# A change to a kernel

A Trainium2 kernel in raw Bass. Each change is traced through the code before it is run; then its result is given, and at the end why.

## The inputs

From the reference program:

~~~python
D_MODEL = 1024
BATCH = 1
SEQ = 512
DEPTH = 1
DEC_BATCH = 1
DEC_SEQ = 512
PAST_LEN = 128
GRID_W = 64
HA = 4
DK_A = 128
DV_A = 128
CONV_K = 5
CHUNK = 64
HB = 8
DH_B = 64
WIN_ROWS = 8
WIN_COLS = 16
N_EXPERTS = 16
EC_FACTOR = 2
D_EXPERT = 2048
RMS_EPS = 1e-6
N_MOD = 6
A_QKV_W = HA * DK_A * 2 + HA * DV_A
A_Z_W = HA * DV_A
A_W = HA * DV_A
B_W = HB * DH_B
IN_WIDTHS = (A_QKV_W, A_Z_W, 2 * HA, 2 * HA, B_W, B_W, B_W, D_MODEL, D_MODEL)
IN_WIDTH = sum(IN_WIDTHS)
kernel_name = "hybrid_deltanet_natten_ec_moe_encoder"
_drawn_inputs = setup_inputs
def setup_inputs(seed: int = 0) -> dict:
    key = jax.random.key(seed)
    ks = jax.random.split(key, 24)
    nrm = lambda k, shp, s: jax.random.normal(k, shp, jnp.float32) * s
    dt = jnp.exp(jax.random.uniform(ks[10], (DEPTH, 2, HA), jnp.float32,
                                    minval=float(np.log(1e-3)), maxval=float(np.log(1e-1))))
    return {
        "x_prompt": nrm(ks[0], (BATCH, SEQ, D_MODEL), 1.0),
        "x_sample": nrm(ks[1], (DEC_BATCH, DEC_SEQ, D_MODEL), 1.0),
        "c_prompt": nrm(ks[2], (BATCH, D_MODEL), 1.0),
        "c_sample": nrm(ks[3], (DEC_BATCH, D_MODEL), 1.0),
        "w_ada": nrm(ks[4], (DEPTH, D_MODEL, N_MOD * D_MODEL), D_MODEL ** -0.5),
        "b_ada": nrm(ks[5], (DEPTH, N_MOD * D_MODEL), 0.02),
        "norm1_g": 1.0 + nrm(ks[6], (DEPTH, D_MODEL), 0.02),
        "w_in": nrm(ks[7], (DEPTH, D_MODEL, IN_WIDTH), D_MODEL ** -0.5),
        "conv_w": nrm(ks[8], (DEPTH, CONV_K, A_QKV_W), CONV_K ** -0.5),
        "a_log": jnp.log(jax.random.uniform(ks[9], (DEPTH, 2, HA), jnp.float32, minval=1.0, maxval=16.0)),
        "dt_bias": dt + jnp.log(-jnp.expm1(-dt)),
        "gn_w": 1.0 + nrm(ks[11], (DEPTH, DV_A), 0.02),
        "rpb": nrm(ks[12], (DEPTH, HB, 2 * WIN_ROWS - 1, 2 * WIN_COLS - 1), 0.02),
        "w_oa": nrm(ks[13], (DEPTH, A_W, D_MODEL), A_W ** -0.5),
        "w_ob": nrm(ks[14], (DEPTH, B_W, D_MODEL), B_W ** -0.5),
        "w_out": nrm(ks[15], (DEPTH, D_MODEL, D_MODEL), D_MODEL ** -0.5),
        "norm2_g": 1.0 + nrm(ks[16], (DEPTH, D_MODEL), 0.02),
        "w_router": nrm(ks[17], (DEPTH, D_MODEL, N_EXPERTS), D_MODEL ** -0.5),
        "w_gate": nrm(ks[18], (DEPTH, N_EXPERTS, D_MODEL, D_EXPERT), D_MODEL ** -0.5),
        "w_up": nrm(ks[19], (DEPTH, N_EXPERTS, D_MODEL, D_EXPERT), D_MODEL ** -0.5),
        "w_down": nrm(ks[20], (DEPTH, N_EXPERTS, D_EXPERT, D_MODEL), D_EXPERT ** -0.5),
        "final_g": 1.0 + nrm(ks[21], (D_MODEL,), 0.02),
    }
def setup_inputs(seed=0):
    import zlib
    import numpy as np
    out = dict(_drawn_inputs(seed))
    spreads = {}
    factors = {'norm1_g': 3.298, 'gn_w': 4.468, 'rpb': 7.283, 'norm2_g': 2.814, 'final_g': 2.756}
    for name, (base, spread) in spreads.items():
        noise = np.random.default_rng([zlib.crc32(name.encode()), seed]).standard_normal(out[name].shape)
        drawn = base * np.exp(spread * noise) if base else spread * noise
        out[name] = __import__('jax').numpy.asarray(drawn.astype(out[name].dtype))
    for name, factor in factors.items():
        out[name] = (out[name] * factor).astype(out[name].dtype)
    return out
~~~

## The kernel

This version passes the check below. Parts that the changes do not touch are left out, as marked.

~~~python
from contextlib import ExitStack
import concourse.bass as bass
from concourse import mybir
F32 = mybir.dt.float32
F32R = mybir.dt.float32r
U32 = mybir.dt.uint32
ALU = mybir.AluOpType
ACT = mybir.ActivationFunctionType
AX_X = mybir.AxisListType.X
P = 128
D_MODEL = 1024
SEQ = 512
GROUPS = 2
TOK = GROUPS * SEQ
KD = D_MODEL // P
# ... lines 16 to 19 left out
HA = 4
# ... lines 21 to 23 left out
NCHUNK = SEQ // CHUNK
# ... lines 25 to 62 left out
    def __init__(self, eng, sem, before=0):
        self.eng, self.sem, self.before, self.n = eng, sem, before, 0
# ... lines 65 to 123 left out
PROJ_TILES = A_TILES + GATE_TILE
# ... lines 125 to 141 left out
def phase_front(nc, a, m, ps, conv_dram, early_dram, mod_dram, first):
    NU = PROJ_TILES * GROUPS
# ... lines 144 to 150 left out
    with ExitStack() as ctx:
# ... lines 152 to 256 left out
        for u in range(NU):
            if convolved(u // GROUPS):
                n_conv[u] = len(n_conv)
        with nc.Block() as block:
# ... lines 261 to 533 left out
            def _(act):
# ... lines 535 to 625 left out
                for u in range(NU):
# ... lines 627 to 635 left out
                finish(NU - 1)
            @block.vector
            def _(dve):
# ... lines 639 to 758 left out
                for u in range(NU):
# ... lines 760 to 796 left out
def phase_deltanet(nc, a, m, ps, conv_dram, early_dram, first):
    NU = HA * GROUPS
    LV = LEVELS - 1
    NC1 = NCHUNK - 1
    SPLIT = NCHUNK // 2
# ... lines 802 to 806 left out
    with ExitStack() as ctx:
# ... lines 808 to 909 left out
        with nc.Block() as block:
            @block.sync
            def _(sp):
                load_gate(sp, a, first, 0)
                for n in range(2, NU):
# ... lines 915 to 920 left out
                sp.wait_ge(tokv_ps, NU)
# ... lines 922 to 926 left out
            def _(pool):
                def times(dst, src, quantity, n, d):
                    return pool.tensor_tensor(dst[:, :, :], src[:, :, :], bcast(tab[:, quantity, tiles(n), head(n, d)], 2, P), ALU.mult)
                def make_kd(n):
                    pool.wait_ge(kn_done, n + 1)
                    for d in range(2):
                        if n >= 1:
                            pool.wait_ge(kv_ps[d], n * NC1)
# ... lines 935 to 972 left out
                for n in range(NU):
                    if n + 1 < NU:
# ... lines 975 to 978 left out
                    if n + 1 < NU:
# ... lines 980 to 983 left out
                make_ro(NU - 1)
            @block.tensor
            def _(pe):
# ... lines 987 to 1007 left out
                def out_turn(n):
                    pe.wait_ge(on_done, n + 1)
                    pe.wait_ge(kn_done, min(n + 3, NU))
                    turn(2, on, oT_ps)
# ... lines 1012 to 1139 left out
                def scan_ws(n, i):
                    for d in range(2):
                        t, half = place(chunks(d)[i])
                        pe.wait_ge(state_done[d], n * NC1 + i)
# ... lines 1144 to 1147 left out
                def scan_kv(n, i):
                    for d in range(2):
# ... lines 1150 to 1152 left out
                        else:
                            pe.wait_ge(vnew_done[d], n * NC1 + i)
                    if i < NC1:
# ... lines 1156 to 1161 left out
                                if turn_over == 1:
                                    mm.then_inc(kv_ps[d], 1)
                def out_states(n, tiles, begin):
                    if begin:
                        pe.wait_ge(qk_done, min(n + 2, NU))
                        if n >= 1:
                            pe.wait_ge(on_done, n)
                    for t in tiles:
                        for d in range(2):
                            for c in (2 * t, 2 * t + 1):
                                if chunks(d)[0] != c:
                                    half = place(c)[1]
                                    pe.matmul(ps[half, 3, t * P:(t + 1) * P], qeT[n % 2][d][:, t, half], state[d][:, chunks(d).index(c), :],
                                              start=begin and t == tiles[0] and d == 0, stop=False, skip_group_check=True)
                def out_chunks(n, tiles):
                    pe.wait_ge(vnew_done[0], (n + 1) * NC1)
                    pe.wait_ge(vnew_done[1], (n + 1) * NC1)
                    for t in tiles:
                        for d in range(2):
                            for half in HALVES:
                                mm = pe.matmul(ps[half, 3, t * P:(t + 1) * P], qkT[n % 2][half, d, t, :], vnew[d][half, t, :],
                                               start=False, stop=d == 1, skip_group_check=True)
                    return mm
                products = iter(range(GROUPS * 3 * KD))
                def gates(count):
                    for _ in range(count):
                        g, r = divmod(next(products), 3 * KD)
                        k, term = divmod(r, 3)
                        if g == 0 and r == 0:
                            pe.wait_ge(gdlo_done, 1)
                            pe.wait_ge(u_sb[0], NU)
                            pe.wait_ge(u_sb[1], NU)
                        w = (gd_hi, gd_hi, gd_lo)[term][:, k, :]
                        x = (m["hh"], m["hl"], m["hh"])[term][:, k, g * SEQ:(g + 1) * SEQ]
                        mm = pe.matmul(ps[:, g, :], w, x, start=(r == 0), stop=(r == 3 * KD - 1))
                        if r == 3 * KD - 1:
                            mm.then_inc(gd_ps, 1)
                tok_k(0)
                tok_q(0)
                rows(0)
                channels(0, 0)
                channels(0, 1)
                tok_v(0)
                gram(0, 0)
                x_turn(0)
                qe_turn(0, 0)
                qe_turn(0, 1)
                for n in range(NU):
                    more = n + 1 < NU
                    for lv in range(LV):
                        y(n, lv)
                        inv_turn(n, lv)
                        if n >= 1:
                            if SPLIT + lv < NCHUNK:
                                scan_ws(n - 1, SPLIT + lv)
                            if lv == 3:
                                out_states(n - 1, (1, 2), True)
                            if lv == 4:
                                out_chunks(n - 1, (1, 2))
                        if lv == 0:
                            gram(n, 1)
                        upd(n, lv)
                        if n >= 1:
                            if SPLIT + lv < NC1:
                                scan_kv(n - 1, SPLIT + lv)
                            if lv == 3:
                                out_states(n - 1, (0, 3), False)
                            if lv == 4:
                                out_chunks(n - 1, (0, 3)).then_inc(o_ps, 1)
                        if lv == 1:
                            qk_turn(n)
                        if lv == 2 and more:
                            rows(n + 1)
                        if lv == 4 and more:
                            tok_k(n + 1)
                    make_u(n)
                    make_w(n)
                    scan_kv(n, 0)
                    if more:
                        channels(n + 1, 0)
# ... lines 1242 to 1249 stand in the diff
                    if n >= 1:
                        out_turn(n - 1)
# ... lines 1252 to 1270 stand in the diff
                        tok_v(n + 1)
# ... lines 1272 to 1287 stand in the diff
                    act.wait_ge(diff_done, 2 * TPG * (n + 1))
                    act.activation(both(dec[:, :, :, :]), both(dec[:, :, :, :]), ACT.Exp, scale=-1.0).then_inc(dec_done, 1)
                def channels(n, i):
                    act.wait_ge(chn_ps, 2 * n + i + 1)
                    if n >= 1:
                        act.wait_ge(gram_ps, 2 * n)
                    act.activation((knT, qnT)[i][:, :, :], ps[:, i, :], ACT.Copy).then_inc(chn_sb, 1)
                def qe_turned(n, d):
                    act.wait_ge(qeT_ps, 2 * n + d + 1)
                    if n >= 2:
                        act.wait_ge(o_ps, n - 1)
                    act.activation(qeT[n % 2][d][:, :, :], ps[:, 4 + d, :], ACT.Copy).then_inc(qeT_sb, 1)
                def x_turned(n):
                    act.wait_ge(xturn_ps, n + 1)
                    if n >= 1:
                        act.wait_ge(y_ps, n * LV)
                    act.activation(both(xT[:, :, :, :]), ps[:, 3, :], ACT.Copy).then_inc(xturn_sb, 1)
                def qk_turned(n):
                    act.wait_ge(qkT_ps, n + 1)
                    if n >= 2:
                        act.wait_ge(o_ps, n - 1)
                    act.activation(both(qkT[n % 2][:, :, :, :]), ps[:, 2, :], ACT.Copy).then_inc(qkT_sb, 1)
                def inverse_turned(n, lv):
                    act.wait_ge(invT_ps, n * LV + lv + 1)
                    if lv == 0 and n >= 1:
                        act.wait_ge(w_ps, n)
                    if lv < LV - 1:
                        for d in range(2):
                            ins = act.activation(slots(invT, d, 0), crossed(4, 5, d), ACT.Copy)
                        ins.then_inc(invT_sb, 1)
                    else:
                        act.activation(invT[:, :, :, :], pair(4, 5), ACT.Copy).then_inc(invT_sb, 1)
                def squares(n):
                    act.wait_ge(o_ps, n + 1)
                    for t in range(TPG):
                        if n * TPG + t:
                            act.wait_ge(osq_done, n * TPG + t)
                        if n >= 1:
                            act.wait_ge(mso_done, n)
                        act.activation(junk[:, :], ps[:, 3, t * P:(t + 1) * P], ACT.Square, accum_out=ssqo[:, t:t + 1]).then_inc(osq_done, 1)
                def make_vb(n, d):
                    act.wait_ge(tokv_ps, n + 1)
                    if n >= 1:
                        act.wait_ge(u_ps[d], n)
                    for t in range(TPG):
                        tt = n % GROUPS * TPG + t
                        ins = act.activation(vb[d][:, t, :], ps[:, 2, t * P:(t + 1) * P], ACT.Copy,
                                             scale=tab[:, BETA, tt, head(n, d):head(n, d) + 1])
                    ins.then_inc(vb_done, 1)
                decay(0)
                channels(0, 0)
                channels(0, 1)
                x_turned(0)
                qe_turned(0, 0)
                qe_turned(0, 1)
                for n in range(NU):
                    more = n + 1 < NU
                    make_vb(n, 0)
                    for lv in range(LV):
                        inverse_turned(n, lv)
                        if lv == 0:
                            make_vb(n, 1)
                        if lv == 1:
                            qk_turned(n)
                    if more:
                        decay(n + 1)
                    else:
                        act.wait_ge(kd_done, 2 * NU)
                        act.wait_ge(gram_ps, 2 * NU)
                        act.wait_ge(first["wg_in"][0], 16)
                        act.activation(gd_hi[:, :, :], first["wg"][0], ACT.Copy).then_inc(gdhi_done, 1)
                    if n >= 1:
                        squares(n - 1)
                    if n == 0:
                        for i in range(4):
                            act.wait_ge(first["out_kept"][i], 16 * GROUPS * PROJ_TILES // 4)
                    act.wait_ge(w_ps, n + 1)
                    for i in range(2):
                        act.activation(wT[:, :, :, i, :].rearrange("p d t c -> p (d t) c"),
                                       ps[:, 4 + i, :].rearrange("p (k c) -> p k c", c=CHUNK), ACT.Copy).then_inc(w_sb, 1)
                    if more:
                        channels(n + 1, 0)
                        channels(n + 1, 1)
                        x_turned(n + 1)
                        qe_turned(n + 1, 0)
                        qe_turned(n + 1, 1)
                gates_v = early_dram[GATE_TILE * P:, :].rearrange("(j p) t -> j p t", p=P)
                def keep_gate(g):
                    act.wait_ge(gd_ps, g + 1)
                    if g == 0:
                        act.wait_ge(qeT_ps, 2 * NU)
# ... lines 1379 to 1386 stand in the diff
            def _(dve):
                def normalize(dst, b, src, n, done):
                    h = n // GROUPS
                    dve.tensor_tensor(dst[:, :, :], ps[:, src, :].rearrange("p (t c) -> p t c", t=TPG),
                                      bcast(rqk[:, h, b, tiles(n)], 2, P), ALU.mult).then_inc(done, 1)
                def make_kn(n):
                    dve.wait_ge(tokk_ps, n + 1)
                    if n >= 1:
                        dve.wait_ge(kd_done, 2 * n)
                        dve.wait_ge(kbe_done, 2 * n)
                        dve.wait_ge(chn_ps, 2 * n)
                    normalize(kn, 1, 2, n, kn_done)
                def make_qn(n):
                    dve.wait_ge(tokq_ps, n + 1)
                    if n >= 1:
                        dve.wait_ge(qe_done, 2 * n)
                        dve.wait_ge(chn_ps, 2 * n)
                    normalize(qn, 0, 3, n, qn_done)
                def differences(n, d):
                    dve.wait_ge(row_ps, n + 1)
                    if n >= 1:
                        dve.wait_ge(qkT_ps, n)
                    for t in range(TPG):
                        tt = n % GROUPS * TPG + t
                        lo = d * HW + t * CHUNK
                        dve.scalar_tensor_tensor(out=dec[:, d, t, :], in0=ps[:, 5 if n == 0 else 2, lo:lo + CHUNK],
                                                 scalar=tab[:, CUM, tt, head(n, d):head(n, d) + 1], in1=posmask[:, d, :],
                                                 op0=ALU.subtract, op1=ALU.add).then_inc(diff_done, 1)
                def make_x(n, d):
                    dve.wait_ge(gram_ps, 2 * n + 1)
                    dve.wait_ge(dec_done, n + 1)
                    if n >= 1:
                        dve.wait_ge(upd_ps, n * LV)
                    for t in range(TPG):
                        tt = n % GROUPS * TPG + t
                        ins = dve.scalar_tensor_tensor(out=xb[:, d, t, :], in0=ps[:, 4, t * CHUNK:(t + 1) * CHUNK],
                                                       scalar=tab[:, BETA, tt, head(n, d):head(n, d) + 1], in1=dec[:, d, t, :],
                                                       op0=ALU.mult, op1=ALU.mult)
                    ins.then_inc(x_done[d], 1)
                def make_qk(n):
                    dve.wait_ge(gram_ps, 2 * n + 2)
                    dve.wait_ge(x_done[1], n + 1)
                    ins = dve.tensor_tensor(dec[:, :, :, :].rearrange("p d t c -> p d (t c)"), bcast(ps[:, 3, 0:HW], 1, 2),
                                            dec[:, :, :, :].rearrange("p d t c -> p d (t c)"), ALU.mult)
                    ins.then_inc(qk_done, 1)
                def mean_square(n):
                    dve.wait_ge(osq_done, (n + 1) * TPG)
                    if n >= 1:
                        dve.wait_ge(ro_done, n)
                    dve.tensor_scalar(mso[:, :], ssqo[:, :], 1.0 / DK, EPS, ALU.mult, ALU.add).then_inc(mso_done, 1)
                def normed_out(n):
                    dve.wait_ge(ro_done, n + 1)
                    if n >= 1:
                        dve.wait_ge(oT_ps, n)
                    dve.tensor_tensor(on[:, :, :], ps[:, 3, :].rearrange("p (t c) -> p t c", t=TPG), bcast(ro[:, :], 2, P),
                                      ALU.mult).then_inc(on_done, 1)
                def gated_out(n):
                    h, g = divmod(n, GROUPS)
                    dve.wait_ge(oT_ps, n + 1)
                    dve.wait_ge(first["cz_in"][n % 2], 16 * (n // 2 + 1))
                    dve.scalar_tensor_tensor(out=m["oaT"][:, h, g * SEQ:(g + 1) * SEQ], in0=ps[:, 2, :],
                                             scalar=m["convT"][:, 60:61], in1=cz[:, n % 2, :],
                                             op0=ALU.mult, op1=ALU.mult).then_inc(oa_done, 1)
                def scan_vnew(n, i):
                    for d in range(2):
                        t, half = place(chunks(d)[i])
                        dve.wait_ge(ws_ps[d], n * NC1 + i)
                        dve.tensor_tensor(vnew[d][half, t, :], vnew[d][half, t, :], ps[half, 6 + d, 0:P],
                                          ALU.subtract).then_inc(vnew_done[d], 1)
                def scan_state(n, i):
                    for d in range(2):
                        c = chunks(d)[i]
                        dve.wait_ge(kv_ps[d], n * NC1 + i + 1)
                        kv = ps[:, 6 + d, P:2 * P]
                        if i == 0:
                            dve.tensor_copy(state[d][:, 1, :], kv).then_inc(state_done[d], 1)
                        else:
                            tt = n % GROUPS * TPG + c // 2
                            dve.scalar_tensor_tensor(out=state[d][:, i + 1, :], in0=state[d][:, i, :],
                                                     scalar=tab[:, ETOT + c % 2, tt, head(n, d):head(n, d) + 1], in1=kv,
# ... lines 1467 to 1494 left out
                for n in range(NU):
                    more = n + 1 < NU
                    for lv in range(LV):
                        i = SPLIT + lv
# ... lines 1499 to 1501 left out
                        if lv == 4 and more:
                            differences(n + 1, 1)
                        inverse(n, lv)
                        if n >= 1 and i < NC1:
# ... lines 1506 to 1508 left out
                        if lv == 3 and more:
                            differences(n + 1, 0)
                    if more:
# ... lines 1512 to 1530 left out
                    if more:
# ... lines 1532 to 1534 left out
                    if more:
# ... lines 1536 to 1541 left out
                for i in range(SPLIT, NCHUNK):
                    scan_vnew(NU - 1, i)
                    if i < NC1:
                        scan_state(NU - 1, i)
                mean_square(NU - 1)
                normed_out(NU - 1)
                gated_out(NU - 1)
        nc.clear_and_free_semaphores(sems)
        nc.all_engine_barrier()
def phase_attention(nc, a, m, ps, early_dram, first, late):
# ... lines 1552 to 1563 left out
    with ExitStack() as ctx:
# ... lines 1565 to 1629 left out
        with nc.Block() as block:
# ... lines 1631 to 1668 left out
            def _(pe):
                ident = m["ident"][:, :]
                products = iter(range(GROUPS * TERMS, GUNITS * TERMS))
                def gates(count):
                    for _ in range(count):
                        u, r = divmod(next(products), TERMS)
                        k, term = divmod(r, 3)
                        tile, g = divmod(u, GROUPS)
                        if r == 0:
                            pe.wait_ge(glo_done, tile)
                            if tile >= 2:
                                pe.wait_ge(gate_sb, u - 1 - GROUPS)
                        w = (ghi, ghi, glo)[term][tile % 2][:, k, :]
                        x = (hh, hl, hh)[term][:, k, g * SEQ:(g + 1) * SEQ]
                        mm = pe.matmul(ps[:, u % 2, :], w, x, start=(r == 0), stop=(r == TERMS - 1))
                        if r == TERMS - 1:
                            mm.then_inc(gate_ps, 1)
# ... lines 1686 to 1723 left out
                for s in range(NSET + 2):
# ... lines 1725 to 1735 left out
                    if s < NSET:
                        gates((GTILES - 1) * GROUPS * TERMS // NSET)
# ... lines 1738 to 1886 left out
def phase_out(nc, a, m, ps, late, early_dram, mod_dram, x2_dram, h2_dram, raw, raw_in, split):
# ... lines 1888 to 1897 left out
    with ExitStack() as ctx:
# ... lines 1899 to 1972 left out
        with nc.Block() as block:
# ... lines 1974 to 2191 left out
            def _(dve):
# ... lines 2193 to 2292 left out
                st.did(dve.tensor_copy(m["gates"][:, :], ps[:, 1, 0:NE]))
                st.did(dve.tensor_copy(m["token"][:, 0:NE], ps[:, 1, NE:2 * NE]))
                st.settle()
def phase_experts(nc, a, m, ps, x2_dram, h2_dram, raw, raw_in, y):
# ... lines 2297 to 2300 left out
    with ExitStack() as ctx:
# ... lines 2302 to 2364 left out
        with nc.Block() as block:
# ... lines 2366 to 2388 left out
            def _(pool):
# ... lines 2390 to 2400 left out
                def body(e, last):
# ... lines 2402 to 2405 left out
                    pool.tensor_copy(gate[:, :], m["gates"][:, bass.ds(e, 1)]).then_inc(gate_ready, 1)
# ... lines 2407 to 2637 left out
def build(nc, a, y):
# ... lines 2639 to 2643 left out
    with ExitStack() as outer:
        ps = outer.enter_context(nc.psum_tensor("ps", [P, 8, 512], F32))
        m = {}
        for name, shape, dt in (("ident", [P, P], F32), ("neghalf", [P, 16], F32), ("gate2", [P, D_MODEL], F32),
                                ("gates", [P, NE], F32), ("token", [P, NE], U32)):
# ... lines 2649 to 2697 left out
~~~

## The check

Each version is built for the chip and then run in the instruction-level simulator with its race detector on. The run must end, and the outputs must be finite and agree with the reference within bounds. A version can fail by a data race, a semaphore race, a deadlock, NaN or inf, wrong values, a read of memory that it has not written, or a refusal by the build. The simulator fills memory that was never written with NaN and refuses most reads of bytes that still belong to an earlier tile.

## Change 1, to the kernel above

~~~diff
--- before.py
+++ after.py
@@ -1242,8 +1242,6 @@
                     scan_ws(n, 1)
                     if more:
                         gram(n + 1, 0)
-                    else:
-                        gates(3)
                     scan_kv(n, 1)
                     if more:
                         tok_q(n + 1)
@@ -1252,19 +1250,11 @@
                     scan_ws(n, 2)
                     if more:
                         channels(n + 1, 1)
-                    else:
-                        gates(3)
                     scan_kv(n, 2)
-                    if not more:
-                        gates(2)
                     scan_ws(n, 3)
                     if more:
                         x_turn(n + 1)
-                    else:
-                        gates(3)
                     scan_kv(n, 3)
-                    if not more:
-                        gates(2)
                     if more:
                         qe_turn(n + 1, 0)
                         qe_turn(n + 1, 1)
@@ -1272,16 +1262,15 @@
                 for i in range(SPLIT, NCHUNK):
                     scan_ws(NU - 1, i)
                     if i < NC1:
-                        gates(3)
                         scan_kv(NU - 1, i)
-                        gates(2)
                 out_states(NU - 1, (1, 2), True)
                 out_states(NU - 1, (0, 3), False)
                 out_chunks(NU - 1, (1, 2))
                 out_chunks(NU - 1, (0, 3)).then_inc(o_ps, 1)
-                gates(GROUPS * 3 * KD - 3 * 3 - 2 * 2 - (NC1 - SPLIT) * 5)
+                gates(14)
+                out_turn(NU - 1)
+                gates(GROUPS * 3 * KD - 14)
                 assert not list(products)
-                out_turn(NU - 1)
             @block.scalar
             def _(act):
                 def decay(n):
@@ -1379,8 +1368,8 @@
                     act.activation(gd_out[:, g, :], ps[:, g, :], ACT.Copy).then_inc(gd_sb, 1)
                     act.wait_ge(gd_sb, g + 1)
                     act.dma_start(gates_v[0][:, g * SEQ:(g + 1) * SEQ], gd_out[:, g, :]).then_inc(gd_kept, 16)
+                squares(NU - 1)
                 keep_gate(0)
-                squares(NU - 1)
                 keep_gate(1)
                 act.wait_ge(gd_kept, 32)
             @block.vector
~~~

### Trace

1. The hunks, in diff order:
   - PE, last unit, after `scan_ws(n, 1)`: the `else: gates(3)` goes (bank 0, `gdlo_done`, `u_sb`).
   - PE, same unit: `gates(3)`, `gates(2)`, `gates(3)`, `gates(2)` around `scan_kv(n, 2)`, `scan_ws(n, 3)` and `scan_kv(n, 3)` go.
   - PE tail loop: `gates(3)` and `gates(2)` go.
   - PE end: one large `gates` call becomes `gates(14)`, `out_turn(NU - 1)`, `gates(GROUPS * 3 * KD - 14)` (banks 0, 1, 2; `on_done`, `oT_ps`).
   - ACT end: `squares(NU - 1)` moves ahead of `keep_gate(0)` (bank 3, `o_ps`, `osq_done`; bank 0, `gd_ps`).

2. Is the product count still right? `products = iter(range(GROUPS * 3 * KD))` with GROUPS = 2 and KD = 1024/128 = 8 gives 48. No other `gates` call remains in the printed lines of this phase. 14 + 34 = 48, so `next(products)` never runs out and `assert not list(products)` holds. The old count also agrees: NC1 − SPLIT = 7 − 4 = 3 (NCHUNK = 8), so 13 + 15 = 28 were spent early and 20 were left. The build-time check closes.

3. Is the accumulation intact across the split? `gates(14)` issues g = 0, r = 0 to 13: `start` at r = 0, no `stop`. Then comes `turn(2, on, oT_ps)`, which writes bank 2. Then g = 0, r = 14 to 23, with `stop` and the first `gd_ps` increment at r = 23, and g = 1, r = 0 to 23 in bank 1. The Trainium skill's PSUM page says that a first matmul clears written-bits only in the 2 KiB bank holding its output, over the quadrants it writes. A start or transpose in bank 2 thus leaves bank 0's open group alone. The 24 terms are the same in the same order, so the sum is unchanged.

4. Can the PE block at `out_turn(NU - 1)` with bank 0 only partly summed? It waits `on_done >= 8` (NU = 4 · 2 = 8) and `kn_done >= min(10, 8) = 8`. Following `on_done` back:
   - `normed_out(7)` waits `ro_done >= 8`, and `oT_ps >= 7`, which came from `out_turn(6)` in unit 7.
   - `make_ro(NU - 1)` on the pool has its waits left out; `mean_square` waits `ro_done`, and the order between them runs through `mso`.
   - `mean_square(7)` waits `osq_done >= 8 * TPG`.
   - Those increments come from `squares(7)` on ACT.

   With the old ACT order, `keep_gate(0)` would sit first, waiting `gd_ps >= 1`, which needs product 24, queued behind `out_turn`: a cycle. The new ACT order puts `squares(NU - 1)` first. It waits `o_ps >= 8`, which the PE raises in `out_chunks(NU - 1, (0, 3)).then_inc(o_ps, 1)` before `gates(14)`, and `mso_done >= 7`, from `mean_square(6)`. Nothing there depends on `gd_ps`. The two hunks belong together, and the cycle does not form.

5. Can `gates(14)` itself stall? Its first product waits `gdlo_done >= 1` and both `u_sb >= 8`. Before the change the same waits stood earlier, ahead of `scan_kv(7, 1)`, so their producers could finish without any later scan step. The issuer of `gdlo_done` is in left-out lines, but a wait moved later on the PE only allows more work beforehand, and the `gd_hi` copy in ACT's last unit precedes `squares(7)`. No new dependency enters.

6. What did the removed early gates order as a side effect? The first removed call made the PE wait `gdlo_done` and `u_sb` before `scan_kv(7, 1)`. Could a later scan have leaned on that?
   - `scan_kv(n, i)` for i ≥ 1 waits `vnew_done[d] >= n * NC1 + i`: for n = 7, i = 1 that is 50, raised by the subtraction that rewrites the `vnew` rows in question.
   - `scan_ws(7, 1)` stood before the removed call, so its `wT` dependency had to be met without it. Later trips wait `state_done[d] >= 49 + i`.
   - `scan_kv(7, 0)` also stood before it. Lines 1150 to 1152 are partly left out, but the call is the same in units 0 to 6, where no gates ran.
   - `out_states` waits `qk_done >= 8` and `on_done >= 7`; `out_chunks` waits both `vnew_done >= 56`.

   Each consumer keeps its own printed semaphore, and no removed wait is the only cover for a printed read.

7. `out_chunks(7)` also reads `qkT[1]`, written by ACT in `qk_turned(7)`. Could the removed gates have supplied that order? ACT issues `qk_turned(7)` at lv = 1, ahead of `inverse_turned(7, 2)` and later, of the `gd_hi` copy, and of the `w_sb` increments for unit 7. The skill describes ACT's queue as strict FIFO, and the PE's use of `wT` in `scan_ws(7, 1)`, before the removed call, follows those `w_sb` increments (its wait lies among lines left out). The order predates the gates and remains.

8. Without gates between them, scan steps follow each other tightly. Does bank 6 or 7 meet DVE and PE together? `scan_vnew` reads `ps[half, 6 + d, 0:P]`, then raises `vnew_done`; `scan_kv(i)` writes that bank after 49 + i. `scan_state` reads columns P to 2P, then raises `state_done`; the next `scan_ws` waits for it. At i = 7 there is no `scan_kv`, and `out_chunks` waits 56. The spacing never protected this; the semaphores do.

9. The last concurrent PSUM uses after the swap:
   - `gates(14)` writes bank 0 while ACT squares read bank 3 and later DVE `normed_out` reads bank 3: different banks.
   - ACT and DVE on bank 3: `normed_out` follows `ro_done`, hence all `osq_done`.
   - `out_turn(7)` writes bank 2. Its earlier reader `gated_out(6)` precedes `normed_out(7)` on DVE, whose completion raises `on_done` to 8. The same wait guarded the old position.
   - `gated_out(7)` reads bank 2 after `oT_ps >= 8`, while the PE writes banks 0 and 1.
   - `keep_gate(0)` reads bank 0 after `gd_ps >= 1`, when the PE has only bank 1 left to write. `keep_gate(1)` waits 2.

10. SBUF and semaphores after the ACT swap: `squares` writes `junk` and `ssqo`, `keep_gate` writes `gd_out`. The copies into `gd_out` come later than before, still after `qeT_ps >= 16`, so any storage shared with earlier buffers is freer. The `ssqo` columns are guarded by `mso_done >= 7`. `gd_ps`, `gd_sb` and `gd_kept` keep their totals of 2, 2 and 32, and ACT still ends on `gd_kept >= 32`, so the clear after the block finds them quiet.

11. Weighing: the riskiest new spot is the PE stopping in `out_turn(NU - 1)` with `gd_ps` still 0. It is closed by `squares(NU - 1)` now standing ahead of `keep_gate(0)`. Bank reuse and accumulation close by bank number and by `on_done`. What remains is left-out code, chiefly the `gdlo_done` producer and `make_ro`. The forecast is a pass.

Verdict before the run: it passes the check (chance of passing: 94 in 100).

### Result

The version passed the check.

## Why change 1 passed

A near version deadlocked:

~~~text
DeadlockException: Deadlock detected!
simulate(): machine quiescent with 5 timeline(s) still parked — deadlock:
  Core 0: PE waits for DVE, DVE waits for ACT, ACT waits for PE.
  The program has branches, so an instruction said to be still to come may never run.
  Core 0: PE is stuck at I-7742 (EventSemaphore, just before kernel.py:990): on_done (Sem183) is 7 and must be >= 8. DVE I-9391 (TensorTensor, kernel.py:1430) would add 1, but comes 3 instructions after I-9387, where DVE is stuck.
[cut]
~~~

From that version to this one:

~~~diff
--- before.py
+++ after.py
@@ -1369,6 +1369,6 @@
                     act.wait_ge(gd_sb, g + 1)
                     act.dma_start(gates_v[0][:, g * SEQ:(g + 1) * SEQ], gd_out[:, g, :]).then_inc(gd_kept, 16)
+                squares(NU - 1)
                 keep_gate(0)
-                squares(NU - 1)
                 keep_gate(1)
                 act.wait_ge(gd_kept, 32)
~~~

The tightest place is the end of the PE and ACT streams. The PE now runs `gates(14)`, then `out_turn(NU - 1)`, and only afterwards the product that raises `gd_ps` to 1 (the 24th of 48). `out_turn` waits `pe.wait_ge(on_done, n + 1)`, that is 8. `on_done` comes from `normed_out(7)` on DVE, which comes after `mean_square(7)` and its wait for `osq_done`; those increments come from `squares(7)` on ACT.

`squares(7)` needs `o_ps >= 8`, raised before `gates(14)`, and `mso_done >= 7`; neither depends on `gd_ps`. With `squares(NU - 1)` ahead of `keep_gate(0)`, the chain runs forward.

The near version has those two ACT lines the other way round and nothing else different. There `keep_gate(0)` waits `gd_ps >= 1` while the PE stands in front of the remaining products. The message shows it: PE stuck with `on_done` at 7 needing 8, DVE waiting for ACT, ACT waiting for PE. The cut text does not print the semaphores DVE and ACT wait on; likely `osq_done` and `gd_ps`.

The deciding rule comes from the code: each engine issues its waits in program order, so an ACT wait for `gd_ps` must not stand before the work that lets the PE reach that increment.

On a chip. No chip run of this version is shown, and a pass in the simulator leaves that open.

The trace in hindsight. The forecast was right. Step 4 decided it: it followed `on_done` back to `squares(7)`, described the cycle under the old ACT order, and named the moved line that prevents it; the near run shows that cycle. The counts recompute: 14 + 34 = 48, 13 + 15 = 28 early products with 20 left, `on_done >= 8`, `vnew_done` 50 and 56. No step's reasoning is false; step 6 only misstates that lines 1150 to 1152 are partly left out, where all three are. Step 5 left the `gdlo_done` producer open and step 4 the waits of `make_ro`, both in left-out lines; steps 6 and 7 leaned on unprinted parts of `scan_kv` and of the `w_sb` wait. The passing run settles these for the simulator.

To carry over. When work is moved behind a wait on one engine, follow that wait back through every engine, and check that no queue on the way first waits for an increment that the moved work now raises later.
